# A change to a kernel

A Trainium2 kernel in raw Bass. Each change is traced through the code before it is run; then its result is given, and at the end why.

## The inputs

From the reference program:

~~~python
D_MODEL = 1024
BATCH = 1
SEQ = 512
DEPTH = 2
DEC_BATCH = 8
DEC_SEQ = 1
PAST_LEN = 4096
PAGE_SIZE = 128
N_MIXERS = 2
N_MLA_LAYERS = (DEPTH + 1) // 2
N_DIL_LAYERS = DEPTH // 2
MLA_HEADS = 16
MLA_NOPE = 64
MLA_ROPE = 32
MLA_VDIM = 64
MLA_Q_LORA = 384
MLA_KV_LORA = 256
ROPE_THETA = 10000.0
MLA_BLOCK_Q = 128
DIL_GROUPS = ((128, 1), (512, 4), (2048, 16))
DIL_HEADS = 8
DIL_HEAD_DIM = 64
D_FF = 4 * D_MODEL
EPS = 1e-6
NEG_INF = -1e30
kernel_name = "mla_dilated_swa_hybrid_step"
~~~

The reference program's inputs, by name, type and shape:

~~~text
x_prompt: float32 [1, 512, 1024]
x_sample: float32 [8, 1, 1024]
cache_mla_ckv: float32 [1, 320, 128, 256]
cache_mla_kpe: float32 [1, 320, 128, 32]
page_table: int32 [8, 32]
state_dil_kv_w128: float32 [1, 8, 128, 2, 8, 64]
state_dil_kv_w512: float32 [1, 8, 512, 2, 8, 64]
state_dil_kv_w2048: float32 [1, 8, 2048, 2, 8, 64]
mla_w_dq: float32 [1, 1024, 384]
mla_g_q: float32 [1, 384]
mla_w_uq: float32 [1, 384, 1536]
mla_w_dkv: float32 [1, 1024, 288]
mla_g_kv: float32 [1, 256]
mla_w_uk: float32 [1, 256, 16, 64]
mla_w_uv: float32 [1, 256, 16, 64]
mla_w_o: float32 [1, 1024, 1024]
dil_w_qkv: float32 [1, 1024, 4608]
dil_w_o: float32 [1, 512, 1024]
norm_mix: float32 [2, 1024]
norm_ffn: float32 [2, 1024]
ffn_w_up: float32 [2, 1024, 4096]
ffn_w_down: float32 [2, 4096, 1024]
norm_final: float32 [1024]
~~~

## The kernel

This version passes the check below. Parts that the changes do not touch are left out, as marked.

~~~python
from contextlib import ExitStack
import numpy as np
import concourse.bass as bass
from concourse import mybir
F32 = mybir.dt.float32
F32R = mybir.dt.float32r
I32 = mybir.dt.int32
ALU = mybir.AluOpType
ACT = mybir.ActivationFunctionType
AX = mybir.AxisListType.X
P = 128
NS = 8
NP = 512
T = NS + NP
# ... lines 15 to 19 left out
H, NOPE, ROPE, VD = 16, 64, 32, 64
# ... lines 21 to 23 left out
GH, E = 8, 64
GROUPS = ((128, 1), (512, 4), (2048, 16))
DIL_SCALE = float(E ** -0.5)
KC = 8
MC = 256
WC = KC * MC
NB_T = NP // P
KPP = 8
# ... lines 32 to 40 left out
        self.n, self.per, self.i = {}, {}, None
    def at(self, name, back=0):
        base = self.n.get(name, 0) - back
        if self.i is not None and self.per.get(name):
            return self.i * self.per[name] + base
        return base
    def tick(self, name, k=1):
        self.n[name] = self.n.get(name, 0) + k
        return self.at(name)
# ... lines 50 to 52 left out
        view.i, view.per = i, per
# ... lines 54 to 59 left out
def program(nc, io):
    with ExitStack() as ctx:
# ... lines 62 to 64 left out
        tmp = sb("tmp", [P, 4, T])
        rstd = sb("rstd", [P, T])
# ... lines 67 to 75 left out
        ident = sb("ident", [P, P])
        ones = sb("ones", [P, P])
        gains = sb("gains", [P, 5 * DT + 5])
        rope = sb("rope", [P, T])
# ... lines 80 to 84 left out
        sq = sb("sq", [P, 2, T])
# ... lines 86 to 160 left out
        oSd = sb("oSd", [P, 4, NS], F32, cx)
# ... lines 162 to 168 left out
        nat = sb("nat", [P, 2, GH * E], F32, cx2)
        vend = sb("vend", [P, 2, GH * E], F32, cx2)
        cx2.close()
        oFar = sb("oFar", [P, 4, NP], F32, cx)
        top = sb("top", [P, 2, NB_T, GH], F32, cx)
        total = sb("total", [P, 2, NB_T, GH], F32, cx)
# ... lines 175 to 178 left out
        sc = sb("sc", [P, 3, 2, 8 * P], F32, cx)
        scT = sb("scT", [P, 4, 4 * P], F32, cx)
        cx.close()
        ps = ctx.enter_context(nc.psum_tensor("ps", [P, 8, 512], F32))
        wukT = gat[0:NOPE, 6:8, :].rearrange("p a n -> p (a n)")[:, 0:H * KVL].rearrange("p (h c) -> p h c", h=H)
        wuv = gat[:, 0, 0:2 * H * VD].rearrange("p (k m) -> p k m", k=2)
        qrep = sq[:].rearrange("p a n -> p (a n)")[:, 0:8 * P].rearrange("p (j h b) -> p j h b", j=8, h=H)
        prod = rstd[:, 0:3 * P].rearrange("p (k n) -> p k n", k=3)
        latent = rstd[:, 0:2 * KVL]
        flat = tmp[:].rearrange("p a n -> p (a n)")
        UC = KPP * 32
# ... lines 190 to 199 stand in the diff
        def turned(a, b0, n, c):
            if n == 1:
                return wt[:, a, b0 // 2, WC // 2 + (b0 % 2) * NP:WC // 2 + (b0 % 2 + 1) * NP][:, c]
            return wt[:, a, b0 // 2:(b0 + n) // 2, WC // 2:].rearrange("p l (b n) -> p l b n", b=2)[:, :, :, c]
        square_sum = sq[:, 0, :]
        squared = [rstd[:], sq[:, 1, :]]
# ... lines 206 to 211 left out
        prodKS = [sq[:, i, 0:GH * E] for i in range(2)]
        valS = [dv[:, 2, i, :] for i in range(4)] + [vend[:, i, :] for i in range(2)] + prodKS
        unit = ps[:].rearrange("p (u a) n -> p u a n", a=2)
        def cols(t, f):
            sl = bass.ds(f, 1) if not isinstance(f, int) else slice(f, f + 1)
            return t[:, sl, :].rearrange("p f (a b) -> p f a b", a=2)
        def part(t, f, hl):
            sl = bass.ds(f, 1) if not isinstance(f, int) else slice(f, f + 1)
            return t[:, sl, hl, :]
        mark = {}
        def semaphore(name):
            return ctx.enter_context(nc.semaphore(name))
# ... lines 224 to 237 left out
        tile_summed = semaphore("tile_summed")
        tile_taken = semaphore("tile_taken")
        tile_ready = semaphore("tile_ready")
        tile_high = semaphore("tile_high")
        tile_low = semaphore("tile_low")
# ... lines 243 to 260 left out
        output_taken = semaphore("output_taken")
        dil_scored = [semaphore(f"dil_scored{i}") for i in range(2)]
        dil_biased = [semaphore(f"dil_biased{i}") for i in range(2)]
        dil_max_ready = semaphore("dil_max_ready")
        dil_exp = semaphore("dil_exp")
        dil_turned = semaphore("dil_turned")
        dil_turn_taken = semaphore("dil_turn_taken")
# ... lines 268 to 273 stand in the diff
        shares_spread = semaphore("shares_spread")
        wuk_in = semaphore("wuk_in")
        wuv_in = semaphore("wuv_in")
        query_copied = semaphore("query_copied")
        new_products = semaphore("new_products")
        new_scores_taken = semaphore("new_scores_taken")
# ... lines 280 to 283 left out
        max_spread = semaphore("max_spread")
# ... lines 285 to 295 left out
        latent_ready = semaphore("latent_ready")
# ... lines 297 to 360 left out
        KINDS = [full, rotary, full, narrow, full] + [pair] * (H // 2)
        PIECES = {narrow: 1, full: 1, rotary: 1, pair: 2}
        DU = GH
# ... lines 364 to 366 left out
        def far(b):
            return slice(NS + b, T, NB_T)
        block = ctx.enter_context(nc.Block())
        @block.tensor
        def _(pe):
# ... lines 372 to 374 left out
                    pe.wait_ge(tile_taken, vw.at("tile_summed"))
                else:
                    if due(vw.at("tile_summed", 3)):
                        pe.wait_ge(tile_taken, vw.at("tile_summed", 3))
                return vw.n.get("tile_summed", 0) % 4 if u is None else u
            def z_end(ins):
                ins.then_inc(tile_summed, 1)
                vw.tick("tile_summed")
            def w_begin():
# ... lines 384 to 391 stand in the diff
                        pe.matmul(ps[:, 2 * u + a, 0:HALF], hi(k), rhs(k, 0)[:, c], start=first, stop=False)
                        pe.matmul(ps[:, 2 * u + a, 0:HALF], hi(k), rhs(k, 1)[:, c], start=False, stop=False)
                    for a in range(2):
                        c = slice(a * HALF, (a + 1) * HALF)
                        ins = pe.matmul(ps[:, 2 * u + a, 0:HALF], lo(k), rhs(k, 0)[:, c], start=False, stop=last)
# ... lines 397 to 409 stand in the diff
            def norm_sum(nt):
                u = z_begin()
                for f in range(nt):
                    n = vw.tick("squares_ready")
                    pe.wait_ge(squares_ready, n)
                    for a in range(2):
                        ins = pe.matmul(ps[:, 2 * u + a, 0:HALF], ones[:], sq[:, (n - 1) % 2, a * HALF:(a + 1) * HALF],
# ... lines 417 to 420 left out
            def split_ready(n):
                pe.wait_ge(tile_low, vw.tick("a", n))
            hA_k = h_mix
            def square_total(u):
                pe.wait_ge(squares_added, (DT - 1) * vw.tick("sums"))
                for a in range(2):
                    ins = pe.matmul(ps[:, 2 * u + a, 0:HALF], ones[:], sq[:, 0, a * HALF:(a + 1) * HALF], start=True, stop=True)
# ... lines 428 to 440 left out
            def first_linear(rhs, early, total=square_total):
                slot = w_begin()
                hi, lo = wparts(slot, 0, KC, MC)
                n = vw.n["tile_summed"]
# ... lines 445 to 447 left out
                pe.wait_ge(tile_taken, vw.at("tile_summed", 2))
# ... lines 449 to 451 left out
                pe.wait_ge(tile_taken, vw.at("tile_summed", 1))
# ... lines 453 to 457 left out
                vw.tick("tile_summed", 3)
# ... lines 459 to 482 left out
            hi, lo = wparts(slot, 0, 2, H * VD)
# ... lines 484 to 494 left out
                    pe.wait_ge(tile_taken, vw.at("tile_summed", 1))
# ... lines 496 to 509 left out
            def project(step):
# ... lines 511 to 513 left out
                if step < 2:
                    hi, lo = wparts(slot_[0], 0, 3, MC)
                    c = slice(step * P, (step + 1) * P)
                    ins = whole(u, lambda k: hi[:, k, c], lambda k: lo[:, k, c], lambda k, hl: cqH[:, k, hl, :], range(3))
                else:
                    hi, lo = wparts(slot_[0], 3 * MC, 2, P)
# ... lines 520 to 542 left out
            def turn_den(p):
                pe.wait_ge(reciprocal_ready, p + 1)
                pe.wait_ge(turned_taken, TURN["den", p, 0])
                pe.transpose(ps[0:8, 4, 0:P], rdens[:], ident[:]).then_inc(turned_ready, 1)
            def spread_den(p):
                pe.wait_ge(share_table_in, 16)
                pe.wait_ge(turned_taken, TURN["share", p, 0])
                for t in range(NB_T):
                    ins = pe.matmul(ps[:, 4, t * P:(t + 1) * P], pick8[:, t * P:(t + 1) * P], rdenT[:], start=True, stop=True,
                                    skip_group_check=True)
                ins.then_inc(turned_ready, 1)
            def values(p):
                pe.wait_ge(turned_taken, TURN["probs", NB_T * p + NB_T - 1, 1] + 1)
                if p:
                    pe.wait_ge(output_taken, p)
# ... lines 558 to 563 left out
            pe.wait_ge(tile_taken, vw.at("tile_summed"))
# ... lines 565 to 569 left out
                    pe.wait_ge(tile_taken, vw.at("tile_summed"))
# ... lines 571 to 596 left out
            pe.wait_ge(tile_taken, vw.at("tile_summed"))
            pe.wait_ge(output_taken, H // 2)
# ... lines 599 to 613 left out
            def spread_max(u):
                pe.wait_ge(unit_max_ready, u + 1)
                pe.matmul(ps[:, 2 + u % 2, 0:P // H], heads[:], max_rows[:, u % 2, :], start=True, stop=True,
                          skip_group_check=True).then_inc(max_spread, 1)
            def unit_values(u):
# ... lines 619 to 622 left out
                for c in range(2 * KPP):
                    r = 32 * (c % 4)
                    n = 2 * u + c // KPP
                    ins = pe.matmul(ps[r:r + 32, 4 + b % 2, k * KVL:(k + 1) * KVL], pfin[u % 2][:, c * 32:(c + 1) * 32],
                                    gat[:, n % GR, (c % KPP) * KVL:(c % KPP + 1) * KVL], start=(c < 4), stop=(c >= 2 * KPP - 4),
                                    skip_group_check=True)
                    if c % KPP == KPP - 1:
                        ins.then_inc(group_summed, 1)
            def sum_rows(b):
                pe.wait_ge(rows_ready, b + 1)
                for k in range(2):
                    ins = pe.matmul(ps[:, 2 + b % 2, 2 * P:2 * P + 1], heads[:], rowsw[:, b, k:k + 1], start=(k == 0), stop=(k == 1),
                                    skip_group_check=True)
                ins.then_inc(key_den_ready, 1)
            def turn_latent(b):
# ... lines 638 to 643 left out
                pe.matmul(ps[:, 6 + b % 2, 2 * H:3 * H], ones[0:H, :], dnew[:], start=True, stop=True,
                          skip_group_check=True).then_inc(latent_ready, 1)
# ... lines 646 to 667 left out
            def mlp():
                first_linear(h_ffn, EARLY)
                linear(KC, 2, MC, h_ffn)
                for hf in range(2):
# ... lines 672 to 674 left out
                    def down(i):
                        for m in range(2):
                            us = None
                            for kk in range(2):
                                slot = w_begin()
                                hi, lo = wparts(slot, 0, KC, MC)
                                if kk == 0:
                                    pe.wait_ge(tile_taken, vw.at("tile_summed", 2))
                                    us = [(vw.n["tile_summed"] + mt) % 4 for mt in range(2)]
# ... lines 684 to 691 left out
                            vw.tick("tile_summed", 2)
# ... lines 693 to 701 left out
            def sample_step(tile):
                if tile == NEW_SCORES:
                    pe.wait_ge(products_ready, 1)
                    u = z_begin()
                    for hp in range(2):
                        ins = pe.matmul(ps[:, 2 * u, hp * 96:(hp + 1) * 96], half[:, hp, :],
                                        prodS[:].rearrange("p g t b -> p (g t b)"), start=(hp == 0), stop=True,
                                        skip_group_check=True)
# ... lines 710 to 736 left out
            for p_, (gi, part_) in enumerate(QKV):
# ... lines 738 to 742 left out
                pe.wait_ge(tile_taken, vw.at("tile_summed"))
                src = (dq, dk, None)[part_]
# ... lines 745 to 749 left out
            pe.wait_ge(tile_taken, vw.at("tile_summed"))
            def d_scores(k):
                p, kind = dil_unit(k)
                for a in range(2):
                    if k:
                        pe.wait_ge(dil_biased[a], k)
# ... lines 756 to 780 left out
            def d_turn(k, j):
# ... lines 782 to 785 left out
                for a in range(2):
                    for i in range(len(d_blocks(k, j))):
                        ins = pe.transpose(ps[:, 4 + n % 2, (2 * a + i) * P:(2 * a + i + 1) * P],
                                           sc[:, k % 3, a, (2 * j + i) * P:(2 * j + i + 1) * P], ident[:])
                ins.then_inc(dil_turned, 1)
            def d_values(k, j):
                p, kind = dil_unit(k)
                n = 4 * k + j
                pe.wait_ge(dil_turn_taken, n + 1)
                if j == 0 and k >= 2:
                    pe.wait_ge(dil_out_taken, k - 1)
                for i, (g, t, kb, start, stop) in enumerate(d_blocks(k, j)):
                    for a in range(2):
                        h = 2 * p + a
                        ins = pe.matmul(ps[a * E:(a + 1) * E, 6 + kind, t * P:(t + 1) * P], dv[:, g, kb, h * E:(h + 1) * E],
# ... lines 801 to 831 stand in the diff
            vw.tick("tile_summed")
            for f in range(DT):
                pe.wait_ge(final_ready, f + 1)
                u = z_begin()
                for t in range(NB_T):
                    pe.transpose(ps[:, 2 * u, t * P:(t + 1) * P], tmp[:, f % 4, NS + t * P:NS + (t + 1) * P], ident[:])
                z_end(pe.transpose(ps[0:NS, 2 * u + 1, 0:P], tmp[:, f % 4, 0:NS], ident[:]))
            mark["last"] = vw.at("tile_summed")
        @block.sync
        def _(sp):
            vw = View()
            copied = [0]
            def chunk(*pairs):
# ... lines 845 to 848 left out
                for off, (a, b), src in pairs:
                    dst = wraw[:, slot, off:off + a * b].rearrange("p (a b) -> p a b", a=a)
                    sp.dma_start(dst, src).then_inc(chunk_in[slot], 16)
# ... lines 852 to 855 left out
            def state_copies():
                for gi, (w, d) in enumerate(GROUPS):
# ... lines 858 to 860 left out
                    for b in range(NS):
                        src = io["state"][gi][b, 1:wb].rearrange("r c -> (r c)").rearrange(
                            "(u a n) -> u a n", u=cuts, a=16)
                        dst = io["ds"][gi][b, 0:wb - 1].rearrange("r c -> (r c)").rearrange(
# ... lines 865 to 868 left out
            def copy_some(n):
                for _ in range(n):
                    if copied[0] < len(copies):
                        dst, src = copies[copied[0]]
                        sp.dma_start(dst, src).then_inc(states_copied, 16)
                        copied[0] += 1
            sp.dma_start(ident[:], io["ident"]).then_inc(ident_in, 16)
# ... lines 876 to 883 left out
            for dst, name in ((rope, "rope"), (causal, "causal"), (dist, "dist"), (sdist, "sdist"), (heads, "heads"),
                              (sel, "sel"), (poff, "poff")):
                sp.dma_start(dst[:], io[name]).then_inc(tables_in, 16)
# ... lines 887 to 889 left out
            chunk((0, (KC, MC), wsrc(io["w_dq"], 0, KC, 0, MC)))
            chunk((0, (KC, P), wsrc(io["w_dq"], 0, KC, MC, P)))
# ... lines 892 to 901 left out
                    sp.dma_start(io["kpe_s"], natc[0:NS, NB_T, KVL:]).then_inc(latents_stored, 16)
                copy_some(2)
            chunk((0, (KC, MC), wsrc(io["w_omla"], 0, KC, 0, MC)))
            chunk((0, (KC, MC), wsrc(io["w_omla"], 0, KC, MC, MC)))
            sp.wait_ge(output_ready, H // 2)
# ... lines 907 to 912 stand in the diff
                up, down = io["w_up"][layer], io["w_down"][layer]
                for hf in range(2):
                    for c in range(8):
                        chunk((0, (KC, MC), wsrc(up, 0, KC, (hf * 8 + c) * MC, MC)))
                        copy_some(c % 3 == 1)
                    for c in range(8):
                        chunk((0, (KC, MC), wsrc(down, hf * 16 + (c % 2) * KC, KC, (c // 2) * MC, MC)))
                        copy_some(c % 3 == 1)
            mlp(0)
            def store_nat(slot, *pairs):
                sp.wait_ge(tile_taken, mark["rows"].pop(0))
                for dst, src in pairs:
                    sp.dma_start(dst, src).then_inc(rows_stored if slot is None else nat_stored[slot], 16)
            ce = GH * E
# ... lines 927 to 996 left out
            for s_ in range(2):
                sp.wait_ge(nat_stored[s_], NATS[s_] * 16)
# ... lines 999 to 1008 left out
        def _(dve):
            vw = View()
            def link(ins):
                ins.then_inc(dve_step, 1)
                dve.wait_ge(dve_step, vw.tick("dve_step"))
            def z_take(u=None):
                u = vw.n.get("tile_summed", 0) % 4 if u is None else u
                dve.wait_ge(tile_summed, vw.tick("tile_summed"))
# ... lines 1017 to 1021 left out
            def slot_begin():
                n = vw.tick("a")
                if due(vw.at("a", 4)):
                    dve.wait_ge(tile_low, vw.at("a", 4))
                return (vw.n["a"] - 1) % 4
            def rsqrt(width, root=rstd[:]):
                if due(vw.at("a")):
                    dve.wait_ge(tile_low, vw.at("a"))
# ... lines 1030 to 1032 left out
                dve.wait_ge(tile_taken, vw.at("tile_summed"))
                dve.reciprocal(y, x).then_inc(inverse_ready, 1)
# ... lines 1035 to 1041 left out
            def add_square(f):
                n = vw.tick("norm_squared")
                if f:
# ... lines 1045 to 1047 left out
                    dve.tensor_tensor(square_sum, square_sum, squared[f % 2], ALU.add).then_inc(squares_added, 1)
                    vw.tick("squares_added")
            def norm_lo(f, g, h):
                dve.wait_ge(norm_high, vw.tick("norm_high"))
                dve.scalar_tensor_tensor(out=h(f, 1), in0=xT[:, f, :], scalar=gains[:, g + f:g + f + 1],
                                         in1=h(f, 0).bitcast(F32), op0=ALU.mult, op1=ALU.subtract).then_inc(norm_low, 1)
# ... lines 1054 to 1084 left out
            dve.wait_ge(tile_taken, vw.at("tile_summed"))
            link(dve.tensor_tensor(kpeT[64:96, :], kpeT[64:96, :], rstd[64:96, :], ALU.mult))
            rsqrt(KVL, root_kv)
            for f in range(2):
                vw.tick("a")
                scaled(ckvT[:, f, :], ckvT[:, f, :], 5 * DT + 3 + f, root_kv).then_inc(tile_ready, 1)
# ... lines 1091 to 1095 left out
            for f in range(3):
                g = 5 * DT + f
                dve.wait_ge(cq_high, f + 1)
                dve.scalar_tensor_tensor(out=cqH[:, f, 1, :], in0=cq[:, f, :], scalar=gains[:, g:g + 1],
                                         in1=cqH[:, f, 0, :].bitcast(F32), op0=ALU.mult, op1=ALU.subtract).then_inc(cq_low, 1)
# ... lines 1101 to 1125 left out
                    dve.wait_ge(tile_taken, vw.at("tile_summed"))
# ... lines 1127 to 1132 left out
            for n in range(NI + 3):
                p, t = n // NB_T, n % NB_T
                if n < NI:
                    dve.wait_ge(scores_ready, n + 1)
                    s_ = slice(2 * (n % 2), 2 * (n % 2) + 2)
# ... lines 1138 to 1140 left out
                    dve.tensor_scalar(nbs[:, s_], mxs[:, s_], -MLA_SCALE, None, ALU.mult).then_inc(max_ready, 1)
                if t == 1 and p:
                    dve.wait_ge(probs_ready, 2 * NB_T * p)
                    dve.reciprocal(rdens[:], dens[:, (p - 1) % 2, :]).then_inc(reciprocal_ready, 1)
                if t == 2 and p:
                    dve.wait_ge(output_ready, p)
                    dve.wait_ge(turned_taken, TURN["share", p - 1, 0] + 1)
                    s_ = slot_begin()
                    dve.tensor_tensor(tmp[:, s_, NS:], ps[:, 5, :], shareP[:], ALU.mult).then_inc(output_taken, 1)
# ... lines 1150 to 1173 left out
            dve.wait_ge(tile_low, vw.at("a"))
# ... lines 1175 to 1255 left out
            def mlp(last=False):
                rsqrt(D)
                for hf in range(2):
                    def up(i):
                        for j in range(4):
                            u = z_take()
                            s_ = slot_begin()
                            out = cols(tmp, s_)
                            free(dve.scalar_tensor_tensor(out=out, in0=zt(u), scalar=0.0, in1=rooted(u), op0=ALU.max, op1=ALU.mult))
                            dve.wait_ge(tile_taken, vw.at("tile_summed"))
                            dve.tensor_tensor(tmp[:, s_, :], tmp[:, s_, :], tmp[:, s_, :], ALU.mult).then_inc(tile_ready, 1)
                    loop(dve, vw, 4, {"tile_summed": 4, "a": 4}, up)
                    if hf == 0:
                        loop(dve, vw, 2, {"tile_summed": 4}, lambda i: [residual(i * 4 + j) for j in range(4)])
# ... lines 1270 to 1281 left out
            dve.wait_ge(tile_low, vw.at("a"))
            bh = lambda t: t.rearrange("p (b h) -> p b h", b=NS)
            new = lambda g: sN[:, g, :, :].rearrange("p h b -> p b h")
            def score_sample(n):
# ... lines 1286 to 1294 left out
                dve.tensor_reduce(sS[:, gi, b, :], prodKS[n % 2].rearrange("p (h e) -> p h e", h=GH), AX,
                                  ALU.add).then_inc(keys_summed, 1)
            def sample_step(tile):
# ... lines 1298 to 1312 left out
                    dve.wait_ge(tile_taken, vw.at("tile_summed"))
# ... lines 1314 to 1319 left out
                if tile == MAX_TURN:
                    u = z_take()
                    free(dve.tensor_reduce(mxs[0:64, 0:1], ps[0:64, 2 * u, 0:P], AX, ALU.max))
                    dve.wait_ge(tile_taken, vw.at("tile_summed"))
                    dve.tensor_scalar(mS[0:64, 1, :], ident[0:64, 0:64], mxs[0:64, 0:1], None, ALU.mult).then_inc(sample_max_known, 1)
# ... lines 1325 to 1327 left out
                    dve.wait_ge(tile_taken, vw.at("tile_summed"))
# ... lines 1329 to 1332 left out
                if tile == SUM_SPREAD - 1:
# ... lines 1334 to 1336 left out
                    dve.tensor_tensor(m3, m3, sS[:, 2, :, :], ALU.add).then_inc(sample_summed, 1)
# ... lines 1338 to 1341 left out
                    dve.wait_ge(tile_taken, vw.at("tile_summed"))
# ... lines 1343 to 1346 left out
                if 0 <= b < NS:
                    u = z_take()
                    own = [ps[hp * E:(hp + 1) * E, 2 * u, hp:4 * GH:GH + 2] for hp in range(2)]
                    dve.tensor_copy(mine[0:E, :, b], own[0]).then_inc(sample_out_taken, 1)
# ... lines 1351 to 1358 left out
                        dve.wait_ge(tile_taken, vw.at("tile_summed"))
# ... lines 1360 to 1373 left out
            a0 = vw.at("a")
            for s_ in range(2):
                dve.wait_ge(nat_stored[s_], NATS[s_] * 16)
            def d_max(k):
                p, kind = dil_unit(k)
                if k >= 3:
                    dve.wait_ge(dil_turned, 4 * (k - 2))
                w = 7 * P if kind == 0 else 8 * P
                for a in range(2):
                    flat_ = ps[:, 2 * a:2 * a + 2, :].rearrange("p b n -> p (b n)")
                    slope = -(2.0 ** -(2 * p + a + 1)) / DIL_SCALE
                    dve.wait_ge(dil_scored[a], k + 1)
                    if kind == 0:
                        dve.scalar_tensor_tensor(out=sc[:, k % 3, a, 0:w], in0=dist[:, 0:w], scalar=slope, in1=flat_[:, 0:w],
                                                 op0=ALU.mult, op1=ALU.add).then_inc(dil_biased[a], 1)
                    else:
                        four = lambda x: x.rearrange("p (b n) -> p b n", b=NB_T)
                        dve.scalar_tensor_tensor(out=four(sc[:, k % 3, a, :]),
                                                 in0=dist[:, 7 * P:].rearrange("p (o n) -> p o n", o=1).to_broadcast([P, NB_T, 2 * P]),
                                                 scalar=slope, in1=four(flat_), op0=ALU.mult, op1=ALU.add).then_inc(dil_biased[a], 1)
                for a in range(2):
                    h = 2 * p + a
                    dve.wait_ge(dil_biased[a], k + 1)
                    if kind == 0:
                        dve.tensor_reduce(top[:, 0, 1:4, h], sc[:, k % 3, a, 0:6 * P].rearrange("p (t n) -> p t n", t=3), AX, ALU.max)
                        ins = dve.tensor_reduce(top[:, 0, 0, h:h + 1], sc[:, k % 3, a, 6 * P:w], AX, ALU.max)
                    else:
                        ins = dve.tensor_reduce(top[:, 1, :, h], sc[:, k % 3, a, :].rearrange("p (b n) -> p b n", b=NB_T), AX, ALU.max)
                link(ins)
                dve.tensor_scalar(nb[:, k % 3, :, :], top[:, kind, :, 2 * p:2 * p + 2], -DIL_SCALE, None,
                                  ALU.mult).then_inc(dil_max_ready, 1)
# ... lines 1405 to 1418 stand in the diff
                link(dve.tensor_tensor(prodS[r, 0], prodS[r, 0], prodS[r, 2], ALU.add))
# ... lines 1420 to 1450 stand in the diff
                norm_lo(f, 3 * DT, h_ffn)
            mlp(last=True)
            rsqrt(D)
            dve.wait_ge(tile_low, vw.at("a"))
            def final(f):
                scaled(tmp[:, f % 4, :], xT[:, f, :], 4 * DT + f).then_inc(final_ready, 1)
            final(0)
            for f in range(DT):
# ... lines 1459 to 1461 left out
                c = slice(f * P, (f + 1) * P)
# ... lines 1463 to 1465 left out
        def _(act):
            vw = View()
            landed = [0, 0]
            def split_w(z=True):
                c = vw.n.get("w", 0)
                kind = KINDS[c] if vw.i is None and c < len(KINDS) else full
                if z:
                    act.wait_ge(tile_summed, vw.at("tile_summed"))
# ... lines 1474 to 1481 left out
            def split(dst, src, z=False):
                n = vw.tick("a")
                if z:
                    act.wait_ge(tile_taken, vw.tick("tile_summed"))
                else:
                    act.wait_ge(tile_ready, vw.tick("tile_ready"))
                act.activation(dst, src, ACT.Copy).then_inc(tile_high, 1)
            def slot():
                return vw.n.get("a", 0) % 4
            def root(dst=rstd[:]):
                act.wait_ge(inverse_ready, vw.tick("inverse_ready"))
                act.activation(dst, tmp[:, 1, :], ACT.Sqrt).then_inc(root_ready, 1)
            def norm_square(f, ready):
                vw.tick("norm_squared")
                n = (DT - 1) * vw.n.get("tiles_normed", 0) + f - 2
                act.wait_ge(tile_taken, ready)
# ... lines 1498 to 1502 left out
            def norm_hi(f, g, h):
                act.activation(h(f, 0), xT[:, f, :], ACT.Copy, scale=gains[:, g + f:g + f + 1]).then_inc(norm_high, 1)
            scratch = tmp[:].rearrange("p a n -> p (a n)")[:, 0:D]
            def token_square(t, src):
                act.activation(scratch[0:src.shape[0], :], src, ACT.Square, accum_out=token_squares[t]).then_inc(tokens_squared, 1)
# ... lines 1508 to 1520 left out
            vw.tick("tile_summed", 6)
            root()
            vw.tick("tile_summed", 2)
            split_w()
            act.wait_ge(tile_taken, 8)
            for f in range(2):
                act.activation(sq[:, f, :], ckvT[:, f, :], ACT.Square).then_inc(squares_ready, 1)
            vw.tick("tile_summed")
# ... lines 1529 to 1532 left out
            vw.tick("tile_summed", 3)
            split_w()
            vw.tick("tile_summed")
            act.wait_ge(tile_taken, vw.at("tile_summed"))
            for f in range(3):
                g = 5 * DT + f
                act.activation(cqH[:, f, 0, :], cq[:, f, :], ACT.Copy, scale=gains[:, g:g + 1]).then_inc(cq_high, 1)
            for f in range(3):
# ... lines 1541 to 1544 left out
                act.activation(sq[:, f % 2, :], cq[:, f, :], ACT.Square).then_inc(squares_ready, 1)
            split_w()
            root()
            vw.tick("tile_summed", 3 + NB_T)
            split_w()
            vw.tick("tile_summed", NB_T + 1)
            vw.tick("tile_summed", 3)
# ... lines 1552 to 1576 left out
            for n in range(NI + 4):
# ... lines 1578 to 1580 left out
                if t == 2 and p:
                    taken(("share", p - 1, 0))
                    if p >= 2:
                        act.wait_ge(output_taken, p - 1)
# ... lines 1585 to 1594 left out
                if t == 2 and p:
                    act.wait_ge(output_taken, p)
                    n_ = vw.n.get("a", 0) % 4
                    vw.tick("a")
                    act.activation(hA[:, p - 1, 0, NS:], tmp[:, n_, NS:], ACT.Copy).then_inc(tile_high, 1)
                if t == 3 and n < NI - NB_T:
                    vw.tick("tile_summed", 3)
                    if p < H // 2 - 3:
                        split_w()
            act.wait_ge(tile_summed, vw.tick("tile_summed"))
# ... lines 1605 to 1611 left out
            vw.tick("tile_summed")
# ... lines 1613 to 1625 left out
            def place_probs(u):
# ... lines 1627 to 1629 left out
                for g in range(2):
                    for q in range(2):
                        dst = pfin[u % 2][64 * q:64 * q + 64, :].rearrange("p (g s h) -> p g s h", g=2, s=KPP)[:, g, :, 0:H]
                        src = pturn[u % 2][64 * g:64 * g + 64, :].rearrange("p (s h) -> p s h", s=KPP)[:, :, H * q:H * (q + 1)]
                        ins = act.activation(dst, src, ACT.Copy)
                ins.then_inc(probs_placed, 1)
            def weigh_units(b):
                act.wait_ge(low_ready, b + 1)
                act.activation(wts[:, b, :], nb3[:, b, :], ACT.Exp, bias=low[:, b:b + 1], scale=-1.0).then_inc(unit_weights, 1)
# ... lines 1639 to 1660 left out
            res0 = vw.at("tile_summed")
            for c in range(4):
                vw.tick("tile_summed", 2)
# ... lines 1664 to 1670 left out
                    act.wait_ge(tile_summed, vw.at("tile_summed"))
# ... lines 1672 to 1677 left out
                vw.tick("tile_summed")
# ... lines 1679 to 1684 left out
                                vw.tick("tile_summed")
# ... lines 1686 to 1691 left out
                            vw.tick("tile_summed", 2)
# ... lines 1693 to 1696 left out
                    res = vw.at("tile_summed")
# ... lines 1698 to 1702 left out
                        vw.tick("tile_summed", 2)
# ... lines 1704 to 1710 left out
            vw.tick("tile_summed")
            root()
            for p_, (gi, part_) in enumerate(QKV):
                for c in range(2):
                    tile = 4 * p_ + 2 * c
                    vw.tick("tile_summed", 2 + units_after(tile))
                    if tile == MAX_SPREAD:
                        act.wait_ge(exponents_ready, 1)
                        act.activation(sS[:], sS[:], ACT.Exp, scale=DIL_SCALE)
                        act.activation(sN[:], sN[:], ACT.Exp, scale=DIL_SCALE).then_inc(sample_exp, 1)
                    split_w()
                    vw.tick("tile_summed", units_after(tile + 1))
                vw.tick("tile_summed", 1 + (len(kept_tiles(gi)) if part_ == 1 else NB_T if part_ == 2 else 0))
            def d_exp(k, i):
                p, kind = dil_unit(k)
                if i == 0:
                    act.wait_ge(dil_max_ready, k + 1)
                t = i if kind else FIRST[i]
                c = slice(i * 256, i * 256 + (P if kind == 0 and t == 0 else 256))
                for a in range(2):
                    h = 2 * p + a
                    act.activation(sc[:, k % 3, a, c], sc[:, k % 3, a, c], ACT.Exp, bias=nb[:, k % 3, t, a:a + 1],
                                   scale=DIL_SCALE, accum_out=total[:, kind, t, h:h + 1]).then_inc(dil_exp, 1)
            def d_taken(k, j):
                n = 4 * k + j
                act.wait_ge(dil_turned, n + 1)
                if n >= 4:
                    act.wait_ge(dil_values_used, n - 3)
# ... lines 1739 to 1752 stand in the diff
            act.wait_ge(rows_stored, 16 * ST_V)
            for c in range(2):
                vw.tick("tile_summed", 4)
                for f in range(4 * c, 4 * c + 4):
                    norm_square(f, res0 + f + 1)
                    norm_hi(f, 3 * DT, h_ffn)
                split_w()
            mlp(last=True)
            vw.tick("tile_summed")
            root()
        @block.gpsimd
        def _(pool):
            vw = View()
            def sub(dst, src, hi):
                return pool.tensor_tensor(dst, src, hi.bitcast(F32), ALU.subtract)
            def split_w():
                c = vw.n.get("w", 0)
                kind = KINDS[c] if vw.i is None and c < len(KINDS) else full
                pool.wait_ge(chunk_high, vw.tick("w"))
                for dst, src in kind(c % 2):
                    ins = sub(dst(1), src, dst(0))
                ins.then_inc(chunk_low, 1)
            def split(dst, src, hi):
                pool.wait_ge(tile_high, vw.tick("a"))
                sub(dst, src, hi).then_inc(tile_low, 1)
# ... lines 1778 to 1802 left out
            pool.wait_ge(output_taken, H // 2)
# ... lines 1804 to 1835 left out
            mlp(last=True)
def constants():
    half = ROPE // 2
    inv = np.float32(10000.0) ** (-np.arange(half, dtype=np.float32) / np.float32(half))
    pos = np.concatenate([np.full(NS, PAST), np.arange(NP)]).astype(np.float32)
    ang = (pos[:, None] * inv[None, :].astype(np.float32)).astype(np.float32).T
# ... lines 1842 to 1848 stand in the diff
    dd = i[:, None] - i[None, :]
    table = lambda ok, value: np.where(ok, value, far)
    before, here = table(dd <= 0, dd + P), table(dd >= 0, dd)
    blocks = [before, here] * 3 + [here, table(dd >= 0, 4 * dd), table((dd >= 0) & (dd % 4 == 0), 4 * dd)]
    slopes = 2.0 ** -(np.arange(1, GH + 1))
    sd = np.concatenate([-(d * (P - i))[:, None] * slopes[None, :] / DIL_SCALE for _, d in GROUPS], 1)
    halves = np.zeros((P, 2, P), np.float32)
    halves[0:64, 0], halves[64:, 1] = 1, 1
    return {
# ... lines 1858 to 1863 stand in the diff
        "poff": (i % 16).astype(np.float32)[:, None],
    }
def kernel(**inputs):
    import concourse.bacc as bacc
    from concourse.bass_utils import run_bass_kernel_spmd
    a = {k: np.asarray(x) for k, x in inputs.items()}
    columns = lambda x: x.reshape(-1, P).T
    arrays = {
        "xp": a["x_prompt"].reshape(NP, D), "xs": a["x_sample"].reshape(NS, D),
        "ckv_pool": a["cache_mla_ckv"].reshape(-1, KPP * KVL), "kpe_pool": a["cache_mla_kpe"].reshape(-1, KPP * ROPE),
        "pt": a["page_table"].reshape(NS * NG, 8),
        "state0": a["state_dil_kv_w128"].reshape(NS, -1, 2 * GH * E),
        "state1": a["state_dil_kv_w512"].reshape(NS, -1, 2 * GH * E),
        "state2": a["state_dil_kv_w2048"].reshape(NS, -1, 2 * GH * E),
# ... lines 1878 to 1882 left out
        "gains": np.concatenate([columns(x) for x in (
# ... lines 1884 to 1891 left out
    io, feed = {}, {}
    for name, x in arrays.items():
        x = np.ascontiguousarray(x)
        feed[f"in_{name}"] = x
        io[name] = nc.dram_tensor(f"in_{name}", x.shape, mybir.dt.from_np(x.dtype), kind="ExternalInput").ap()
    for name, shape in outs.items():
        io[name] = nc.dram_tensor(f"out_{name}", shape, F32, kind="ExternalOutput").ap()
    io["q_scr"] = nc.dram_tensor("q_scratch", (6, 4 * GH * E), F32, kind="Internal").ap()
# ... lines 1900 to 1911 left out
~~~

## The check

Each version is built for the chip and then run in the instruction-level simulator with its race detector on. The run must end, and the outputs must be finite and agree with the reference within bounds. A version can fail by a data race, a semaphore race, a deadlock, NaN or inf, wrong values, a read of memory that it has not written, or a refusal by the build. The simulator fills memory that was never written with NaN and refuses most reads of bytes that still belong to an earlier tile.

## Change 1, to the kernel above

~~~diff
--- before.py
+++ after.py
@@ -190,10 +190,11 @@
         pexp = [flat[:, i * UC:(i + 1) * UC] for i in range(2)]
         pturn = [flat[:, (2 + i) * UC:(3 + i) * UC] for i in range(2)]
         pfin = [flat[:, (4 + 2 * i) * UC:(6 + 2 * i) * UC] for i in range(2)]
-        peak = rstd[0:GH, 0:NP]
-        share = sq[0:GH].rearrange("p a n -> p (a n)")[:, 0:2 * NP].rearrange("p (k n) -> p k n", k=2)
-        whole_den = sc[0:GH, 0, 0, 0:NP]
-        spread = rope[0:GH, 0:4 * P]
+        peak = rstd[:, 0:P]
+        whole_den = rstd[:, P:2 * P]
+        far_den = rstd[:, 2 * P:3 * P]
+        share = sq[:, 0, 0:2 * P].rearrange("p (k n) -> p k n", k=2)
+        spread = rope[:, 0:4 * P]
         token_squares = [den[:, t:t + 1] for t in range(NB_T)] + [rden[0:NS, 0:1]]
         token_diag = [pr[:, 0, 0, t * P:(t + 1) * P] for t in range(NB_T)] + [pr[0:NS, 0, 1, 0:NS]]
         root_kv = kh_rows[:, 0:T]
@@ -268,6 +269,7 @@
         dil_values_used = semaphore("dil_values_used")
         dil_out_taken = semaphore("dil_out_taken")
         stats_turned = semaphore("stats_turned")
+        spread_in = semaphore("spread_in")
         peak_ready = semaphore("peak_ready")
         shares_exp = semaphore("shares_exp")
         shares_ready = semaphore("shares_ready")
@@ -384,8 +386,10 @@
                 slot = vw.n.get("w", 0) % 2
                 pe.wait_ge(chunk_low, vw.tick("w"))
                 return slot
-            def whole(u, hi, lo, rhs, ks, start=True, stop=True):
+            def whole(u, hi, lo, rhs, ks, start=True, stop=True, ready=None):
                 for n, k in enumerate(ks):
+                    if ready:
+                        pe.wait_ge(tile_low, ready + k + 1)
                     first, last = start and n == 0, stop and n == len(ks) - 1
                     for a in range(2):
                         c = slice(a * HALF, (a + 1) * HALF)
@@ -397,13 +401,14 @@
                 return ins
             def wparts(slot, off, nk, m):
                 return [whl[:, slot, hl, off:off + nk * m].rearrange("p (k m) -> p k m", k=nk) for hl in range(2)]
-            def linear(nk, m_tiles, m, rhs, after=None):
+            def linear(nk, m_tiles, m, rhs, after=None, ready=None):
                 slot = w_begin()
                 hi, lo = wparts(slot, 0, nk, m)
                 for mt in range(m_tiles):
                     u = z_begin()
                     c = slice(mt * P, (mt + 1) * P)
-                    ins = whole(u, lambda k: hi[:, k, c], lambda k: lo[:, k, c], rhs, range(nk))
+                    ins = whole(u, lambda k: hi[:, k, c], lambda k: lo[:, k, c], rhs, range(nk),
+                                ready=ready if mt == 0 else None)
                     z_end(ins)
                     if after:
                         after(mt)
@@ -801,31 +806,45 @@
                                         scT[:, n % 4, (2 * a + i) * P:(2 * a + i + 1) * P], start=start, stop=stop,
                                         skip_group_check=True)
                 ins.then_inc(dil_values_used, 1)
+            def turn_stats(n, src):
+                for t in range(NB_T):
+                    pe.matmul(ps[32 * t:32 * t + GH, 2 * n, 0:P], src[:, 0, t, :], ident[:], start=True, stop=True, skip_group_check=True)
+                for b in range(NB_T):
+                    for t in range(NB_T):
+                        r = slice(32 * t, 32 * t + 32)
+                        ins = pe.matmul(ps[32 * t:32 * t + GH, 2 * n + 1, b:P:NB_T], src[r, 1, b, :], ident[r, r], start=True, stop=True,
+                                        skip_group_check=True)
+                ins.then_inc(stats_turned, 1)
             d_scores(0)
             for k in range(DU):
                 if k + 1 < DU:
                     d_scores(k + 1)
                 d_turn(k, 0)
+                if k == DU - 1:
+                    for a in range(2):
+                        pe.wait_ge(dil_biased[a], DU)
+                    turn_stats(0, top)
                 for j in range(4):
                     if j < 3:
                         d_turn(k, j + 1)
+                    if k == DU - 1 and j == 2:
+                        turn_stats(1, total)
                     d_values(k, j)
-            for a in range(2):
-                pe.wait_ge(dil_biased[a], DU)
-            for n, src in enumerate((top, total)):
+            pe.wait_ge(spread_in, 16)
+            pe.wait_ge(shares_ready, 1)
+            for p in range(4):
+                if p == 3:
+                    pe.wait_ge(dil_out_taken, DU)
                 for kind in range(2):
                     for t in range(NB_T):
-                        ins = pe.transpose(ps[0:GH, 2 * n + kind, t * P:(t + 1) * P], src[:, kind, t, :], ident[:])
-            ins.then_inc(stats_turned, 1)
-            pe.wait_ge(dil_out_taken, DU)
-            pe.wait_ge(shares_ready, 1)
-            for p in range(4):
-                for kind in range(2):
-                    ins = pe.matmul(ps[:, 2 * p + kind, :], spread[:, p * P:(p + 1) * P], share[:, kind, :], start=True, stop=True)
+                        r = slice(32 * t, 32 * t + GH)
+                        ins = pe.matmul(ps[:, 2 * p + kind, t * P:(t + 1) * P], spread[r, p * P:(p + 1) * P], share[r, kind, :],
+                                        start=True, stop=True, skip_group_check=True)
                 ins.then_inc(shares_spread, 1)
-            split_ready(4)
+            first = vw.at("a")
+            vw.tick("a", 4)
             for c in range(2):
-                linear(4, 4, 2 * MC, hA_k)
+                linear(4, 4, 2 * MC, hA_k, ready=None if c else first)
             mlp()
             u = z_begin()
             square_total(u)
@@ -907,6 +926,7 @@
             sp.dma_start(wukT, io["w_ukT"].rearrange("p (h c) -> p h c", h=H)).then_inc(wuk_in, 16)
             sp.wait_ge(group_summed, NG * (NS - 1))
             sp.dma_start(wuv, wsrc(io["w_uv"], 0, 2, 0, H * VD)).then_inc(wuv_in, 16)
+            sp.dma_start(spread, io["spread"]).then_inc(spread_in, 16)
             chunk((0, (KC, MC), wsrc(io["w_omla"], 0, KC, 2 * MC, MC)))
             chunk((0, (KC, MC), wsrc(io["w_omla"], 0, KC, 3 * MC, MC)))
             def mlp(layer):
@@ -1405,14 +1425,13 @@
             def d_out(k):
                 p, kind = dil_unit(k)
                 dve.wait_ge(dil_values_used, 4 * (k + 1))
-                dst = oFar[:, p, :] if kind else tmp[:, (a0 + p) % 4, NS:]
-                dve.tensor_copy(dst, ps[:, 6 + kind, :]).then_inc(dil_out_taken, 1)
-            for k in range(DU + 2):
-                if k < DU:
-                    d_max(k)
-                if k >= 2:
-                    d_out(k - 2)
-            for hp in range(2):
+                if kind:
+                    ins = dve.tensor_copy(oFar[:, p, :].rearrange("q (p b) -> q b p", b=NB_T),
+                                          ps[:, 7, :].rearrange("q (b p) -> q b p", b=NB_T))
+                else:
+                    ins = dve.tensor_copy(tmp[:, (a0 + p) % 4, NS:], ps[:, 6, :])
+                ins.then_inc(dil_out_taken, 1)
+            def sample_out(hp):
                 r = slice(hp * E, (hp + 1) * E)
                 link(dve.tensor_tensor(prodS[r], vS[r], sN[r, :, hp::2, :], ALU.mult))
                 link(dve.tensor_tensor(prodS[r, 0], prodS[r, 0], prodS[r, 1], ALU.add))
@@ -1420,31 +1439,43 @@
                 link(dve.tensor_tensor(prodS[r, 0], prodS[r, 0], mine[r], ALU.add))
                 rd = mS[r, 2, :].rearrange("p (b h) -> p h b", b=NS)[:, hp::2, :]
                 link(dve.tensor_tensor(oSd[r], prodS[r, 0], rd, ALU.mult))
-            byq = lambda x: x.rearrange("q (p b) -> q p b", b=NB_T)
-            bybl = lambda x: x.rearrange("q (b p) -> q p b", b=NB_T)
-            dve.wait_ge(stats_turned, 1)
-            link(dve.tensor_copy(peak, ps[0:GH, 0, :]))
-            link(dve.tensor_tensor(byq(peak), byq(peak), bybl(ps[0:GH, 1, :]), ALU.max))
-            dve.tensor_tensor(share[:, 0, :], ps[0:GH, 0, :], peak, ALU.subtract)
-            dve.tensor_tensor(byq(share[:, 1, :]), bybl(ps[0:GH, 1, :]), byq(peak), ALU.subtract).then_inc(peak_ready, 1)
-            dve.wait_ge(shares_exp, 1)
-            dve.tensor_tensor(whole_den, share[:, 0, :], ps[0:GH, 2, :], ALU.mult)
-            link(dve.tensor_tensor(byq(peak), byq(share[:, 1, :]), bybl(ps[0:GH, 3, :]), ALU.mult))
-            link(dve.tensor_tensor(whole_den, whole_den, peak, ALU.add))
-            link(dve.reciprocal(peak, whole_den))
-            dve.tensor_tensor(share[:, 0, :], share[:, 0, :], peak, ALU.mult)
-            dve.tensor_tensor(share[:, 1, :], share[:, 1, :], peak, ALU.mult).then_inc(shares_ready, 1)
+            def share_exponents():
+                dve.wait_ge(stats_turned, 1)
+                link(dve.tensor_copy(peak, ps[:, 0, 0:P]))
+                link(dve.tensor_tensor(peak, peak, ps[:, 1, 0:P], ALU.max))
+                for kind in range(2):
+                    ins = dve.tensor_tensor(share[:, kind, :], ps[:, kind, 0:P], peak, ALU.subtract)
+                ins.then_inc(peak_ready, 1)
+            def shares():
+                dve.wait_ge(shares_exp, 1)
+                dve.wait_ge(stats_turned, 2)
+                dve.tensor_tensor(whole_den, share[:, 0, :], ps[:, 2, 0:P], ALU.mult)
+                link(dve.tensor_tensor(far_den, share[:, 1, :], ps[:, 3, 0:P], ALU.mult))
+                link(dve.tensor_tensor(whole_den, whole_den, far_den, ALU.add))
+                link(dve.reciprocal(peak, whole_den))
+                for kind in range(2):
+                    ins = dve.tensor_tensor(share[:, kind, :], share[:, kind, :], peak, ALU.mult)
+                ins.then_inc(shares_ready, 1)
+            for k in range(DU + 2):
+                if k < DU:
+                    d_max(k)
+                if k == DU + 1:
+                    shares()
+                if k >= 2:
+                    d_out(k - 2)
+                if k in (3, 4):
+                    sample_out(k - 3)
+                if k == 5:
+                    for f in range(4):
+                        dve.tensor_copy(tmp[:, (a0 + f) % 4, 0:NS], oSd[:, f, :])
+                if k == DU:
+                    share_exponents()
             for p in range(4):
                 dve.wait_ge(shares_spread, p + 1)
-                near_ = tmp[:, (a0 + p) % 4, NS:]
+                near_ = tmp[:, slot_begin(), NS:]
                 dve.tensor_tensor(near_, near_, ps[:, 2 * p, :], ALU.mult)
-                link(dve.tensor_tensor(bybl(oFar[:, p, :]), bybl(oFar[:, p, :]), byq(ps[:, 2 * p + 1, :]), ALU.mult))
-                ins = dve.tensor_tensor(byq(near_), byq(near_), bybl(oFar[:, p, :]), ALU.add)
-            ins.then_inc(output_taken, 1)
-            dve.wait_ge(output_taken, H // 2 + 1)
-            for f in range(4):
-                s_ = slot_begin()
-                dve.tensor_copy(tmp[:, s_, 0:NS], oSd[:, f, :]).then_inc(tile_ready, 1)
+                link(dve.tensor_tensor(oFar[:, p, :], oFar[:, p, :], ps[:, 2 * p + 1, :], ALU.mult))
+                dve.tensor_tensor(near_, near_, oFar[:, p, :], ALU.add).then_inc(tile_ready, 1)
             for f in range(DT):
                 residual(f)
                 add_square(f)
@@ -1739,14 +1770,17 @@
                 w = P if k % 2 == 0 and j == 3 else 2 * P
                 two = lambda x: x.rearrange("p (a c) -> p a c", a=2)[:, :, 0:w]
                 act.activation(two(scT[:, n % 4, :]), two(ps[:, 4 + n % 2, :]), ACT.Copy).then_inc(dil_turn_taken, 1)
+            def share_exp():
+                act.wait_ge(peak_ready, 1)
+                act.activation(share, share, ACT.Exp, scale=DIL_SCALE).then_inc(shares_exp, 1)
             for k in range(DU + 1):
                 for j in range(4):
                     if k:
                         d_taken(k - 1, j)
+                    if k == DU and j == 2:
+                        share_exp()
                     if k < DU:
                         d_exp(k, j)
-            act.wait_ge(peak_ready, 1)
-            act.activation(share, share, ACT.Exp, scale=DIL_SCALE).then_inc(shares_exp, 1)
             for f in range(4):
                 split(hA[:, f, 0, :], tmp[:, slot(), :])
             res0 = vw.at("tile_summed")
@@ -1842,7 +1876,6 @@
     rope = np.zeros((P, T), np.float32)
     rope[64:96] = np.concatenate([np.cos(ang), np.cos(ang)])
     rope[96:128] = np.concatenate([-np.sin(ang), np.sin(ang)])
-    rope[0:GH, 0:4 * P] = np.arange(4 * P)[None, :] // E == np.arange(GH)[:, None]
     i = np.arange(P)
     causal = np.where(i[None, :] <= i[:, None], 0.0, 10 * NEG).astype(np.float32)
     far = -NEG * 256
@@ -1858,6 +1891,7 @@
         "ident": np.eye(P, dtype=np.float32), "ones": np.ones((P, P), np.float32), "rope": rope, "causal": causal,
         "dist": np.concatenate(blocks, 1).astype(np.float32), "sdist": sd.astype(np.float32),
         "half": halves.reshape(P, 2 * P),
+        "spread": (np.arange(4 * P)[None, :] // E == i[:, None] % 32).astype(np.float32),
         "heads": (i[:, None] % H == i[None, :] % H).astype(np.float32),
         "pick8": (i[:8, None] == 2 * (np.arange(NP)[None, :] // P) + np.arange(NP)[None, :] % P // VD).astype(np.float32),
         "sel": (i[None, :] // 16 == np.arange(8)[:, None]).astype(np.float32),
~~~

### Trace

1. Hunks in order.
- Views: `peak`, `whole_den` and `far_den` become `[128,128]` slices of `rstd`. `share` becomes `[128,2,128]` in `sq[:,0]`. `spread` covers all partitions of `rope[:,0:512]`.
- New semaphore `spread_in`.
- `whole` and `linear` gain `ready`, a `tile_low` wait per k on `mt == 0`.
- PE: `turn_stats` fills banks 0–3 inside trip k=7. The spread becomes 32 matmuls into banks 0–7. `split_ready(4)` is removed.
- SP: a DMA into `spread`.
- DVE: `d_out` reorders the far output. `sample_out` and the `oSd` copies move into the loop. `share_exponents` and `shares` are new. The `output_taken` increment and wait are removed, and `tile_ready` is incremented per p.
- ACT: `share_exp` moves to k=8, j=2.
- Constants: a `spread` table replaces rows 0:8 of `rope`.

2. Are `top` and `total` written before `turn_stats` reads them? DU=8, and `w = P if k % 2 == 0` points to kind = k%2. `turn_stats(0, top)` follows `d_turn(7,0)`, and `turn_stats(1, total)` follows `d_turn(7,3)`. The waits inside `d_turn` are left out (lines 782–785). The `dil_max_ready` increment follows `link(ins)` on the last reduce, and `d_exp(7,0)` waits for 8, so a `dil_exp` wait there would cover both. Banks 0–3 are released by `pe.wait_ge(dil_biased[a], DU)`.

3. Is the indexing in `turn_stats` right? Near: `src[:,0,t,:]` is K=128, M=8, with output at partitions 32t..32t+7 of bank 2n, columns 0:128. Far: `far(b)` takes tokens b, b+4, and so on, so row q of block b is token 4q+b. With q = 32t+q', that token is in tile t at column 4q'+b. The output `b:P:NB_T` has 32 columns, matching `ident[r, r]`.
- b=0, t=0: columns 0, 4, …, 124 of quadrant 0.
- b=3, t=3: columns 3, …, 127 of quadrant 3.

Every matmul has `start=True`. The Trainium skill, "PSUM — Partial Sum Buffer", states that this clears bits and leaves data, so earlier b columns survive. Consecutive far matmuls use row tiles 0, 32, 64, 96 into bank 2n+1, each in its own quadrant. That page's measured collision concerns one bank × quadrant, while its vendor quotation forbids different row tiles on one bank at all. This place stays doubtful.

4. What do the full-partition reads see? `ps[:, 0, 0:P]` covers 128 partitions, of which 32 hold statistics. The rest hold scores that `d_max(7)` read across the whole of banks 0–3, so they are written and finite. `share` = exp(scale·(x − peak)) ≤ 1, and one of the two equals 1. The reciprocal on a junk row is infinite only on an exact zero sum. The spread reads only `slice(32*t, 32*t+GH)`. Each DVE instruction takes one PSUM input, and its SBUF inputs start at partition 0. No NaN follows from these lines.

5. Is there a wait cycle?
- DVE at k=8: `d_out(6)` needs `dil_values_used` ≥ 28, produced in PE trip k=6. `share_exponents` then needs `stats_turned` ≥ 1, issued after `d_turn(7,0)`.
- ACT at k=8: `d_taken(7,0..2)`, then `peak_ready`, then `d_taken(7,3)`.
- PE: `d_turn(7,3)` reuses bank 5 (n=31), last read by `d_taken(7,1)`, which precedes `share_exp`.
- DVE at k=9: `shares` needs `shares_exp` ≥ 1 and `stats_turned` ≥ 2, neither of which depends on `d_out(7)`. `d_out(7)` needs 32, which follows `d_taken(7,3)`.

Each wait is met by work that does not depend on it. `turn_stats(1)` writes banks 2 and 3 while DVE reads banks 0 and 1, which are disjoint.

6. Are the spread banks free of other engines? Banks 0–3 are covered by `shares_ready`, incremented after linked reads of them. Banks 4 and 5 are covered by `pe.wait_ge(dil_turn_taken, n + 1)` = 32 in `d_values(7,3)`. Banks 6 and 7 are covered by `dil_out_taken` ≥ 8 at p=3. All three close.

7. Do the spread matmuls conflict with each other? The line is `pe.matmul(ps[:, 2*p+kind, t*P:(t+1)*P], spread[r, ...], share[r, kind, :])` with `r = slice(32*t, 32*t+GH)` and t innermost.
- p=0, kind=0, t=0: operands at partitions 0–7, output bank 0, all 128 partitions, columns 0:128.
- t=1: operands at 32–39, bank 0, columns 128:256.
- t=2 and t=3: operands at 64–71 and 96–103, still bank 0.
- p=3, kind=1 does the same in bank 7.

The Trainium skill, "TensorE: Matmul & The Clock Gate", takes the row tile from the operands' start partition and states that matmuls in distinct row groups run concurrently, starting a few ns apart. In-order start and end therefore does not keep them from overlapping. The Trainium skill, "PSUM — Partial Sum Buffer", states that two TensorE writes from different row tiles of one tiling mode into one bank × quadrant raise the collision error at four or more fp32 columns, and that software must synchronise them. Here M=128 spans all four quadrants and N=128. No wait lies between the four matmuls, and the only increment is `shares_spread` after the eighth. The old code issued one matmul per bank from partitions 0:8. This is an unordered bank conflict on every schedule.

8. What went with `split_ready(4)`? That wait held the next `linear` until all four p were multiplied and split. Now the first matmuls wait `tile_low` ≥ first+1, which proves only that DVE finished p=0, banks 0 and 1. They write banks 2u and 2u+1 with u = `tile_summed` % 4. The `tile_taken` wait in `z_begin` does not count the spread reads. If u ≠ 0, PE writes a bank that DVE may still be reading for p=u. The count that fixes u runs through lines left out. For mt=1 onward, k=3 of mt=0 has already waited first+4. This is a possible race that comes after step 7.

9. The `spread` DMA overwrites `rope` rows 64:128. It follows `sp.wait_ge(output_ready, H // 2)` and the `group_summed` wait. The readers of `rope` are left out. The PE read is closed by `pe.wait_ge(spread_in, 16)`. The table `col // E == i % 32` selects head 2p or 2p+1 in each quadrant's first eight rows, which is consistent with the statistics layout.

10. Moved DVE work. `sample_out(0)` and `sample_out(1)` end in `link`, so `oSd` is complete before the k=5 copies. Those write columns 0:8 of `tmp`, disjoint from `d_out`'s `NS:`, and many links precede `tile_ready`. `tile_ready` still receives four increments and `slot_begin` ticks four times. `oFar[:,3]` is read after `shares_spread` ≥ 4, which follows `dil_out_taken` ≥ 8. The printed `output_taken` waits stop at H//2 = 8, so the dropped ninth increment blocks none of them. `near_` is multiplied before the `link` and added after it.

11. Weighing. The values and the liveness trace clean. The certain fault is step 7, four row tiles writing one bank × quadrant with no wait between them. The far matmuls of step 3 come earlier, and would give the same class if the rule is applied per bank. Step 8 is later, conditional, and also the same class. The forecast is a PSUM bank conflict reported as a data race. A pass remains possible only if PE queue order is accepted as sufficient and u = 0.

Verdict before the run: it fails with a data race (chance of passing: 35 in 100).

### Result

The version failed with a data race.

~~~text
PsumBankConflict: PSUM bank conflict (core 0): PE WRITE(ps) and the earlier PE WRITE(ps) both use PSUM bank 0, partitions 0-31, and nothing orders them: the earlier instruction is PE instruction #7542 and engine PE is only synchronized with PE instructions through #7533. PSUM collision: two Tensor Engine matmuls from different row tiles (stationary operands at SBUF partitions 0 and 32, tiling mode 32x128) write the same PSUM bank quadrant (partitions 0-127 and 0-127) without ordering. The PE array runs different row tiles of one tiling mode concurrently; on trn2 this is NRT error 1004 (PSUM_COLLISION) at 4 or more fp32 columns per matmul and silently wrong sums at 1-2 columns.
Prior Instruction I-6661 :  PE Matmult wait:S[shares_ready]>=1 out=[dt.float32@ps_set:[[4096, 128], [1, 128]]] in=[dt.float32@sq_set:[[1040, 8], [1, 128]], dt.float32@rope_set:[[520, 8], [1, 128]]] start_tensor_calc=True stop_tensor_calc=True tile_size=(32, 128) tile_position=(0, 0) 
Current Instruction I-6662 :  PE Matmult out=[dt.float32@ps_set+128:[[4096, 128], [1, 128]]] in=[dt.float32@sq_set+33280:[[1040, 8], [1, 128]], dt.float32@rope_set+16640:[[520, 8], [1, 128]]] start_tensor_calc=True stop_tensor_calc=True tile_size=(32, 128) tile_position=(32, 0) 
~~~

## Trying a fix

Step 7 found this. The pair I-6661 and I-6662 is t=0 and t=1 of p=0, kind=0: `share` rows 0 and 32, tile positions (0, 0) and (32, 0), both in bank 0. One repair is a completion wait between successive t. Step 8's unproved early release is guarded too.

~~~diff
--- before.py
+++ after.py
@@ -836,12 +836,15 @@
                 if p == 3:
                     pe.wait_ge(dil_out_taken, DU)
-                for kind in range(2):
-                    for t in range(NB_T):
-                        r = slice(32 * t, 32 * t + GH)
+                for t in range(NB_T):
+                    if t:
+                        pe.wait_ge(shares_spread, NB_T * p + t)
+                    r = slice(32 * t, 32 * t + GH)
+                    for kind in range(2):
                         ins = pe.matmul(ps[:, 2 * p + kind, t * P:(t + 1) * P], spread[r, p * P:(p + 1) * P], share[r, kind, :],
                                         start=True, stop=True, skip_group_check=True)
-                ins.then_inc(shares_spread, 1)
+                    ins.then_inc(shares_spread, 1)
             first = vw.at("a")
             vw.tick("a", 4)
+            pe.wait_ge(tile_low, first + vw.n.get("tile_summed", 0) % 4 + 1)
             for c in range(2):
                 linear(4, 4, 2 * MC, hA_k, ready=None if c else first)
@@ -1472,5 +1475,5 @@
                     share_exponents()
             for p in range(4):
-                dve.wait_ge(shares_spread, p + 1)
+                dve.wait_ge(shares_spread, NB_T * (p + 1))
                 near_ = tmp[:, slot_begin(), NS:]
                 dve.tensor_tensor(near_, near_, ps[:, 2 * p, :], ALU.mult)
~~~

Every t beyond 0 waits for all earlier PE spread matmuls, so no two row tiles meet in one bank; between values of p the banks differ. DVE now waits 4, 8, 12, 16, matching sixteen increments. The added `tile_low` wait, at most first+4, covers DVE's reads of banks 2u and 2u+1 and forms no cycle. The far matmuls keep one row tile per quadrant. Left-out users of `shares_spread` or a hidden later fault remain the risk; a pass is likely. Chance of passing: 84 in 100.

The patched version passed the check.

The pass confirms that waits between the four row tiles close the reported conflict; the patched version was not run on a chip. The patch cures the fault and keeps the change's layout. It gives up the overlap of row tiles within each p. The guard for step 8 was not tested alone, and the count behind u rests on left-out lines; if u is 0 it adds no order. A wait between successive t is one repair, not the only one: different banks for the row tiles would also separate them. The far matmuls of `turn_stats` are left unordered, and the pass does not settle them for a chip.

## Why change 1 failed

The deciding rule is from the Trainium skill, "PSUM — Partial Sum Buffer": software must order writes from different row tiles of one tiling mode into one bank × quadrant, even at disjoint columns. At 128 columns per matmul a chip would be harmed too, with error 1004. Before the change these lines were safe because one matmul filled each bank, with both operands starting at partition 0, so there was only one row tile.

The trace in hindsight. Step 7 decided it and named the reported pair.

Step 3's doubt is settled for the checker: the far matmuls ran earlier unreported and stand in the patched version, so it applies the rule per quadrant. That settles nothing about the chip, where the skill's vendor quotation speaks of whole banks.

Step 8's u stays open. The failing run stopped before the lines it concerns, and the patched version guards them for any u, so neither run shows whether that race was real.

Step 2 rested on the left-out waits of `d_turn` and a guessed `dil_exp` wait. Step 5's `d_turn(7,3)` dependency, step 8's count and step 9's `rope` readers also rested on left-out lines.

To carry over. When a change slices matmul operands at partitions 32·t, list the bank and quadrants that each t writes. Back-to-back matmuls from different row tiles of one tiling mode that write the same quadrants need different banks, or a wait or an explicit drain, because disjoint columns and PE queue order do not separate them.
